# A change to a kernel

A Trainium2 kernel in raw Bass. Each change is traced through the code before it is run; then its result is given, and at the end why.

## The inputs

From the reference program:

~~~python
D_MODEL = 1024
BATCH = 1
SEQ = 128
DEPTH = 2
DEC_BATCH = 1
DEC_SEQ = 512
PAST_LEN = 128
GRID_W = 64
POS_BASE = 10000.0
N_EVEN = (DEPTH + 1) // 2
N_ODD = DEPTH // 2
N_DIR = 2
A_HEADS = 12
A_HEAD_DIM = 64
D_A = A_HEADS * A_HEAD_DIM
DECAY_LORA = 64
AAA_LORA = 64
GATE_LORA = 128
B_GROUPS = 4
B_GROUP_DIM = 64
D_B = B_GROUPS * B_GROUP_DIM
D_C = 512
CONV_WIDTH = 31
D_HEADS = 4
D_HEAD_DIM = 128
D_D = D_HEADS * D_HEAD_DIM
CHUNK = 128
N_EXPERTS = 16
D_EXPERT = 1024
EC_FACTOR = 2
RMS_EPS = 1e-6
LN_EPS = 1e-5
GN_EPS = 64e-5
kernel_name = 'hybrid_rwkv7_fnet_conformer_gmlp_ec_moe_diffusion_step'
~~~

The reference program's inputs, by name, type and shape:

~~~text
x_prompt: float32 [1, 128, 1024]
x_sample: float32 [1, 512, 1024]
state_wkv: float32 [1, 1, 2, 12, 64, 64]
c: float32 [1, 1024]
c_ctx: float32 [1024]
mod_w: float32 [2, 1024, 6144]
mod_b: float32 [2, 6144]
norm_mix: float32 [2, 1024]
norm_ffn: float32 [2, 1024]
final_norm: float32 [1024]
ev_w_in: float32 [1, 1024, 2560]
ev_w_out: float32 [1, 1024, 1024]
ev_mu_rkv: float32 [1, 3, 768]
ev_mu_wag: float32 [1, 3, 1024]
ev_w0: float32 [1, 2, 768]
ev_w1: float32 [1, 2, 1024, 64]
ev_w2: float32 [1, 2, 64, 768]
ev_a0: float32 [1, 2, 768]
ev_a1: float32 [1, 2, 1024, 64]
ev_a2: float32 [1, 2, 64, 768]
ev_g1: float32 [1, 1024, 128]
ev_g2: float32 [1, 128, 768]
ev_k_k: float32 [1, 768]
ev_k_a: float32 [1, 768]
ev_r_k: float32 [1, 12, 64]
ev_gn_w: float32 [1, 768]
ev_gn_b: float32 [1, 768]
od_w_in: float32 [1, 1024, 2048]
od_w_out: float32 [1, 1024, 1024]
od_conv_w: float32 [1, 31, 512]
od_conv_b: float32 [1, 512]
od_cln_g: float32 [1, 512]
od_cln_b: float32 [1, 512]
od_vln_g: float32 [1, 512]
od_vln_b: float32 [1, 512]
od_w_s: float32 [1, 4, 128, 128]
od_b_s: float32 [1, 4, 128]
moe_router: float32 [2, 1024, 16]
moe_router_b: float32 [2, 16]
moe_w_gate: float32 [2, 16, 1024, 1024]
moe_w_up: float32 [2, 16, 1024, 1024]
moe_w_down: float32 [2, 16, 1024, 1024]
~~~

## The kernel

This version passes the check below. Parts that the changes do not touch are left out, as marked.

~~~python
from contextlib import ExitStack, contextmanager
import numpy as np
import concourse.bass as bass
from concourse import mybir
ALU = mybir.AluOpType
ACT = mybir.ActivationFunctionType
AX = mybir.AxisListType
F32 = mybir.dt.float32
F32R = mybir.dt.float32r
U8 = mybir.dt.uint8
U32 = mybir.dt.uint32
P = 128
D = 1024
KC = D // P
NS, NP = 512, 128
T = NS + NP
NT = T // P
ST = NS // P
SEGS = ((0, 0, NS), (1, NS, T))
HP = 6
HD = 64
E = 16
CAPS, CAPP = 2 * NS // E, 2 * NP // E
CAP = CAPS + CAPP
LEVELS = 6
# ... lines 26 to 28 left out
VEC = {}
# ... lines 30 to 35 left out
CST = {}
# ... lines 37 to 49 left out
def build(nc, t):
    ctx = ExitStack()
    with ctx:
        def sb(name, shape, dt=F32):
            return ctx.enter_context(nc.sbuf_tensor(name, shape, dt))
        lasting, passing = {}, {}
        scope = []
        def sem(name):
            if name.startswith(("slab", "act_done", "dve_done", "pool_done", "sp_done", "pe_done", "swdma")):
                if name not in lasting:
                    lasting[name] = ctx.enter_context(nc.semaphore(name))
                return lasting[name]
            if name not in passing:
                passing[name] = scope[-1].enter_context(nc.semaphore(name))
            return passing[name]
# ... lines 65 to 72 left out
        x = sb("x", [P, KC, T])
        h = sb("h", [P, KC, T])
        vec = sb("vec", [P, NVEC])
        cst = sb("cst", [P, NKEEP])
        mod = sb("mod", [P, 2, 6, KC, 2])
        gain = sb("gain", [P, 4, KC, 2])
        mean1024 = sb("mean1024", [P, P])
        mean512 = sb("mean512", [P, P])
# ... lines 81 to 86 stand in the diff
        def pair(q):
            return psf[:, q * 1024:q * 1024 + T]
# ... lines 89 to 95 left out
        def sum_x(pe, k, q=3):
# ... lines 97 to 102 left out
            else:
                pe.drain().then_inc(sem("xsums_ready"), 1)
        def copy_sums(act, q=3):
            act.wait_ge(sem("xsums_ready"), 1).then_inc(sem("xsums_ready"), -1)
            act.activation(h[:, 4], pair(q), ACT.Copy).then_inc(sem("xsums_copied"), 1)
# ... lines 108 to 115 left out
        def V(name, a=0, b=None):
            lo, hi = VEC[name]
            return vec[:, lo + a:(lo + b) if b is not None else hi]
        def C(name):
            lo, hi = CST[name]
            return cst[:, lo:hi] if hi <= NKEEP else work["tables"][:, lo - NKEEP:hi - NKEEP]
        class Carve:
            def __init__(self, at=0):
                self.at = at
                self.area, self.size = work["area"], work["size"]
            def __call__(self, *shape, parts=P):
                n = int(np.prod(shape))
                ap = self.area[0:parts, self.at:self.at + n]
                self.at += n
                assert self.at <= self.size, self.at
                if len(shape) == 1:
                    return ap
                names = "abcde"[:len(shape)]
                kw = {names[i]: shape[i] for i in range(1, len(shape))}
                return ap.rearrange(f"p ({' '.join(names)}) -> p {' '.join(names)}", **kw)
# ... lines 136 to 138 left out
        act_done, dve_done, pool_done, sp_done = (sem(e + "_done") for e in ("act", "dve", "pool", "sp"))
# ... lines 140 to 154 left out
        def expert_memory(layer):
            with ExitStack() as mem:
                def tile(name, shape, dt=F32):
                    work[name] = mem.enter_context(nc.sbuf_tensor(f"{name}_{layer}", shape, dt))
# ... lines 159 to 163 left out
                tile("rows", [P, NT, D])
# ... lines 165 to 195 left out
        def norm(l, n, prefetch=None):
            with stage() as block:
                @block.scalar
                def _(act):
# ... lines 200 to 204 left out
                def _(pe):
# ... lines 206 to 208 left out
                def _(dve):
# ... lines 210 to 213 left out
                    else:
                        dve.wait_ge(sem("spread"), 1).then_inc(sem("spread"), -1)
                        for c in range(KC):
                            dve.scalar_tensor_tensor(h[:, c], x[:, c], V("final", c, c + 1), pair(0), ALU.mult, ALU.mult).then_inc(sem("final_ready"), 1)
                @block.sync
                def _(sp):
# ... lines 220 to 228 left out
        PAIR0 = (NT * 2 * 2 * 4 * P + NT * 2 * 2 * 2 * HD + NT * 2 * 2 * HD, NT * 2 * 2 * 4 * P + NT * 2 * 2 * 2 * HD + NT * 2 * 2 * HD + KC * 3 * P + 2 * P)
# ... lines 230 to 239 left out
        RING, PARTS, EARLY, HERE = 3, 12, 2, 12
        def mod_ring():
            return Carve()(RING, 4, 1024)
        def mod_wide():
            return Carve(RING * 4 * 1024 + 2 * NP)(KC, 62)
        def mod_rows():
            return work["mix"][:, 0:HP].rearrange("p c n -> p (c n)")[:, 0:D]
        def load_mods(sp, n):
            sp.wait_ge(sem("slab_free"), 1).then_inc(sem("slab_free"), -1)
            l, part, k = n // 12, n // 2 % 6, n % 2
# ... lines 250 to 256 stand in the diff
            for b in range(2):
                for q in range(4):
                    last = pe.matmul(ps[32 * q:32 * q + 32, 6 + b], mod_wide()[:, 4 * k + q, 30 - 2 * i:62 - 2 * i], mod_ring()[:, n % RING, q, b * 512:(b + 1) * 512],
                                    start=first, stop=final, tile_position=(0, 32 * q))
# ... lines 261 to 284 stand in the diff
                                        bcast(V(g, 8 * l, 8 * l + 8), 2, 2), ALU.add, ALU.mult).then_inc(dve_done, 1)
            dve.wait_ge(dve_done, 1).then_inc(dve_done, -1)
        def opening():
            mix, lora = work["mix"], work["lora"]
            cv = Carve()
            ring = cv(RING, 4, 1024)
            dfp = cv(2, NP)
            wide = cv(KC, 62)
            th = cv(KC, 2)
            cv = Carve(PAIR0[1])
# ... lines 295 to 306 left out
            with stage() as block:
                @block.sync
                def _(sp):
                    sp.sem_inc(sem("slab_free"), RING)
# ... lines 311 to 314 left out
                    for n in range(HERE):
                        load_mods(sp, n)
# ... lines 317 to 325 left out
                        if n == 11:
# ... lines 327 to 334 stand in the diff
                    pool.memset(mean1024[:, :], 1.0 / D).then_inc(pool_done, 1)
                    pool.memset(mean512[:, :], 1.0 / 512).then_inc(pool_done, 1)
                    pool.memset(ones[:, :], 1.0).then_inc(pool_done, 1)
                    for n, v in enumerate((RMS_EPS, LN_EPS, GN_EPS)):
                        pool.memset(eps[:, n:n + 1], v).then_inc(pool_done, 1)
                    pool.wait_ge(pool_done, 6).then_inc(pool_done, -6)
# ... lines 341 to 343 left out
                    row = C("posrow").rearrange("p (c r) -> p c r", c=4)
                    col = C("poscol").rearrange("p (c w) -> p c w", c=4)
                    for c in range(KC):
                        g = x[:, c, 0:NS].rearrange("p (r w) -> p r w", w=64)
                        pos = bcast(row[:, c], 2, 64) if c < 4 else bcast(col[:, c - 4], 1, 8)
                        pool.tensor_tensor(g, g, pos, ALU.add).then_inc(pool_done, 1)
                        pool.wait_ge(pool_done, 1).then_inc(pool_done, -1)
# ... lines 351 to 353 left out
                    pool.tensor_copy(work["m8"][:, :, :, :].rearrange("p l z n -> p (l z n)"), m32).then_inc(pool_done, 1)
                    pool.wait_ge(pool_done, 1).then_inc(pool_done, -1)
                @block.tensor
                def _(pe):
# ... lines 358 to 387 left out
                    pe.wait_ge(sem("scond"), 1).then_inc(sem("scond"), -1)
# ... lines 389 to 399 left out
                    for c in range(KC):
                        channels(c)
                        if c % 2:
                            mod_slab(pe, 4 + c // 2)
# ... lines 404 to 406 left out
                    mod_slab(pe, 8)
# ... lines 408 to 410 left out
                    mod_slab(pe, 9)
                    mod_slab(pe, 10)
                    along_tokens(1)
                    mod_slab(pe, 11)
                    pe.wait_ge(sem("w1_in"), 16).then_inc(sem("w1_in"), -16)
# ... lines 416 to 421 stand in the diff
                        act.wait_ge(act_done, 1).then_inc(act_done, -1)
                        for name in names:
                            act.sem_inc(sem(name), 1)
                    act.wait_ge(sem("vec_in"), 16).then_inc(sem("vec_in"), -16)
                    act.activation(th, V("cond").rearrange("p (c r) -> p c r", r=2), ACT.Tanh, scale=0.5).then_inc(act_done, 1)
                    done("th")
# ... lines 428 to 432 left out
                    copy_rows(act)
# ... lines 434 to 438 left out
                    for m in range(2):
                        act.activation(ufeat[:, m], pair(1 + m), ACT.Copy).then_inc(act_done, 1)
                    act.wait_ge(act_done, 2).then_inc(act_done, -2)
                    act.sem_inc(sem("u_sbuf"), 1)
                    for tt in range(NT):
                        act.wait_ge(sem("utok_ready"), 1).then_inc(sem("utok_ready"), -1)
                        act.activation(utok[:, tt].rearrange("p m k n -> p (m k n)"), ps[:, tt % 2], ACT.Copy).then_inc(sem("utok_copied"), 1)
# ... lines 446 to 451 stand in the diff
                        done(*(("half_sigmoid",) if s == 2 else ()))
                @block.vector
                def _(dve):
                    def done(n=1):
                        dve.wait_ge(dve_done, n).then_inc(dve_done, -n)
# ... lines 457 to 478 left out
                    dve.wait_ge(sem("th"), 1).then_inc(sem("th"), -1)
                    cond = V("cond").rearrange("p (c r) -> p c r", r=2)
# ... lines 481 to 487 stand in the diff
                    take_gain(dve, 0, 0)
# ... lines 489 to 493 left out
                            prompt(c - 1)
# ... lines 495 to 500 stand in the diff
        def out_weights():
            late = Carve()(3, KC, 256)
            return [Carve(PAIR0[0])(KC, 256)] + [late[:, q] for q in range(3)]
# ... lines 504 to 506 left out
        def out_chunk(pe, m, c, first, last):
            mix = work["mix"]
            for a, b in ((0, NS), (NS, T)):
                mm = pe.matmul(pair(OUT_AT[m])[:, a:b], out_weights()[m // 2][:, c, m % 2 * P:(m % 2 + 1) * P], mix[:, (c + 1) % HP if c < HP else c, a:b], start=first, stop=last)
            return mm
        EARLY_OUT = [c for c in range(KC) if c != HP - 1]
        def even_heads():
            mix, lora, wk = work["mix"], work["lora"], work["area"]
            ca = Carve()
            mat = ca(NT, 2, 2, 4, P)
            xx = ca(NT, 2, 2, 2, HD)
            yw = ca(NT, 2, 2, HD)
# ... lines 519 to 553 left out
            invT = lambda g, z, hh, lo, hi: xx[lo:hi, g, z, 0, hh]
# ... lines 555 to 558 left out
            NZ = LEVELS * NT
# ... lines 560 to 566 left out
            with stage() as block:
                @block.sync
                def _(sp):
# ... lines 570 to 580 left out
                    def load_state(i):
                        sp.dma_start(stin, stv[bass.ds(i, 1)].rearrange("a p z v -> p (a z) v")).then_inc(sem("state_in"), 16)
# ... lines 583 to 591 stand in the diff
                        load_vectors(i + 1)
                        sp.wait_ge(sem("win_free"), 1).then_inc(sem("win_free"), -1)
# ... lines 594 to 599 left out
                        sp.sem_inc(sem("sout_free"), 1)
                        sp.wait_ge(sem("wg_free"), 1).then_inc(sem("wg_free"), -1)
# ... lines 602 to 607 stand in the diff
                    sp.dma_start(outv[HP - 1], sout).then_inc(sem("state_out"), 16)
                    sp.wait_ge(sem("mat_free"), 1).then_inc(sem("mat_free"), -1)
# ... lines 610 to 614 left out
                def _(pe):
                    HALF = ((0, HD), (HD, P))
# ... lines 617 to 667 left out
                    def old_state(j, bank):
                        pe.wait_ge(sem("s0_ready"), 1).then_inc(sem("s0_ready"), -1)
                        for q, (z, tt) in enumerate(steps[j]):
                            pe.matmul(ps[:, bank, q * P:(q + 1) * P], ar[:, z, tt, 0], s0[:, z, tt], start=True, stop=False)
                            for hh in range(2):
                                lo, hi = hh * HD, hh * HD + HD
                                last = pe.matmul(ps[:, bank, q * P + lo:q * P + hi], mat[:, tt, z, hh, 2], vtok[:, tt, lo:hi], start=False, stop=hh == 1)
                        last.then_inc(sem("r_ready"), 1)
                    def heads(following):
                        n = 0
                        for tt in range(NT):
                            for z in range(2):
# ... lines 680 to 686 left out
                                for k, src in enumerate((nb, kp)):
                                    for hh in range(2):
                                        lo, hi = hh * HD, hh * HD + HD
# ... lines 690 to 692 left out
                            if tt == 0:
                                pe.wait_ge(sem("gate_read"), 1).then_inc(sem("gate_read"), -1)
# ... lines 695 to 717 left out
                        def correct(q):
# ... lines 719 to 722 left out
                            for z in range(2):
                                for hh in range(2):
                                    for k, (lo, hi) in enumerate(HALF):
                                        to, te = (lo, hi) if q >= NT else HALF[1 - k]
                                        lhs, rhs = (yw[lo:hi, g, z, hh], invT(g, z, hh, lo, hi)) if q >= NT else (eye64[lo:hi], mat[lo:hi, g, z, hh, 0, lo:hi])
                                        pe.matmul(ps[to:te, zb, slotT(z, hh):slotT(z, hh) + HD], lhs, rhs, start=True, stop=True)
                                    for k, (lo, hi) in enumerate(HALF):
                                        to, te = HALF[1 - k] if q >= NT else (lo, hi)
# ... lines 731 to 733 left out
                        def middle(u):
# ... lines 735 to 737 left out
                            for z in range(2):
                                for hh in range(2):
                                    for k, (lo, hi) in enumerate(HALF):
                                        to, te = HALF[1 - k]
# ... lines 742 to 744 left out
                        def corner_middle(u):
# ... lines 746 to 748 left out
                            for hh in range(2):
                                for z, (lo, hi) in enumerate(HALF):
                                    to, te = HALF[1 - z]
                                    last = pe.matmul(ps[lo:hi, 2 + u % 2, hh * HD:(hh + 1) * HD], mat[lo:hi, g, z, hh, 0, to:te], inv(g, z, hh, lo, hi), start=True, stop=True)
                            last.then_inc(sem("yw_ready"), 1)
                        def corner(g):
                            upto("yw_copied", NZ - NT + g + 1)
                            if g >= 2:
# ... lines 757 to 764 stand in the diff
                            if 0 <= q - 2 < NZ - NT:
                                middle(q - 2)
                            elif q >= 2:
                                corner_middle(q - 2)
                            if q >= NZ:
# ... lines 770 to 775 stand in the diff
                                project(K, 0, (q // 3,))
                        if following:
                            slot_read()
                        for g in range(NT):
                            corner(g)
                            if following and g < 2:
                                a, b = halves[g]
# ... lines 783 to 790 stand in the diff
                        for j, cells in enumerate(steps):
                            if j:
                                old_state(j, 6)
                                if following:
                                    ahead(3 * j)
                                pe.wait_ge(sem("r_copied"), 1).then_inc(sem("r_copied"), -1)
                            for q, (z, tt) in enumerate(cells):
                                for hh in range(2):
                                    lo, hi = hh * HD, hh * HD + HD
                                    last = pe.matmul(ps[:, 7, q * P + lo:q * P + hi], mat[:, tt, z, hh, 0], rs[:, q, lo:hi], start=True, stop=True)
# ... lines 801 to 807 stand in the diff
                                break
                            if j == 1:
                                pe.wait_ge(sem("s_read"), 1).then_inc(sem("s_read"), -1)
                            for q, (z, tt) in enumerate(cells):
# ... lines 812 to 821 stand in the diff
                            if following and tt == NT - 1:
                                last.then_inc(sem("ar_read"), 1)
                            for z in range(2):
                                for hh in range(2):
                                    lo, hi = hh * HD, hh * HD + HD
                                    pe.matmul(pair(3)[lo:hi, tt * P:(tt + 1) * P], us[:, z, tt, lo:hi], mat[:, tt, z, hh, 1], start=False, stop=False)
                                for hh in range(2):
                                    lo, hi = hh * HD, hh * HD + HD
                                    last = pe.matmul(pair(3)[lo:hi, tt * P:(tt + 1) * P], vtok[:, tt, lo:hi], mat[:, tt, z, hh, 3], start=False, stop=z == 1)
                        last.then_inc(sem("y_ready"), 1)
# ... lines 832 to 837 stand in the diff
                        pe.wait_ge(sem("y_sbuf"), 1).then_inc(sem("y_sbuf"), -1)
                        for a, b in halves:
# ... lines 840 to 845 stand in the diff
                                out_chunk(pe, 0, c, c == 0, False)
# ... lines 847 to 874 stand in the diff
                    heads(False)
                @block.scalar
                def _(act):
                    def done(*names):
                        act.wait_ge(act_done, 1).then_inc(act_done, -1)
                        for name in names:
                            act.sem_inc(sem(name), 1)
                    def copy_raw(s):
                        act.wait_ge(sem("e_ready"), 1).then_inc(sem("e_ready"), -1)
                        act.activation(raw[:, place[s]], pair(place[s]), ACT.Copy).then_inc(act_done, 1)
                        done("raw_ready", "e_read")
                    def decay_tanh(z, lw=lw, q=None):
# ... lines 887 to 889 left out
                        act.activation(lw[z], pair(1 - z if q is None else q), ACT.Tanh, scale=0.5, bias=hv[:, 12 + z:13 + z]).then_inc(act_done, 1)
# ... lines 891 to 911 left out
                    def copy_r(j, bank):
                        act.wait_ge(sem("r_ready"), 1).then_inc(sem("r_ready"), -1)
                        n = len(steps[j])
                        act.activation(rs[:, 0:n], ps[:, bank, 0:n * P].rearrange("p (u n) -> p u n", u=n), ACT.Copy).then_inc(act_done, 1)
                        done("r_copied")
                    def copy_gate(*names):
                        act.wait_ge(sem("gate_ready"), 1).then_inc(sem("gate_ready"), -1)
                        act.activation(gate, pair(0), ACT.Copy).then_inc(act_done, 1)
                        done("gate_copied", "wg_free", *names)
                    def copy_bonus():
                        act.wait_ge(sem("bonus_sum"), 1).then_inc(sem("bonus_sum"), -1)
                        act.activation(shf[:, 0], pair(1), ACT.Copy).then_inc(act_done, 1)
# ... lines 924 to 928 left out
                    def heads(following):
                        for tt in range(NT):
                            act.wait_ge(sem("tok_ready"), 1).then_inc(sem("tok_ready"), -1)
                            act.activation(tokm[:, tt].rearrange("p u n -> p (u n)"), ps[:, tt % 2], ACT.Copy).then_inc(act_done, 1)
# ... lines 933 to 936 left out
                            if tt == 1:
                                act.wait_ge(sem("vtok_ready"), 1).then_inc(sem("vtok_ready"), -1)
                                act.activation(vtok.rearrange("p t n -> p (t n)"), pair(1), ACT.Copy).then_inc(act_done, 1)
                                done("vtok_copied")
                        copy_r(0, 1)
                        for u in range(NZ):
                            g, w = u % NT, 4 * HD if u < NZ - NT else 2 * HD
                            act.wait_ge(sem("yw_ready"), 1).then_inc(sem("yw_ready"), -1)
                            act.activation(yw[:, g].rearrange("p z h n -> p (z h n)")[:, 0:w], ps[:, 2 + u % 2, 0:w], ACT.Copy).then_inc(sem("yw_copied"), 1)
                            if u == 3 * KC:
                                act.wait_ge(sem("tail_done"), 1).then_inc(sem("tail_done"), -1)
                                if following:
# ... lines 949 to 956 stand in the diff
                            decay_tanh(0, q=2)
                        for j, cells in enumerate(steps):
                            if j:
                                copy_r(j, 6)
                            if following:
# ... lines 962 to 967 left out
                            act.activation(cells_of(usf, j), ps[:, 7, 0:2 * P].rearrange("p (u n) -> p u n", u=2), ACT.Copy).then_inc(act_done, 1)
                            if j == 0:
                                act.activation(us[:, :, ST], ps[:, 7, 2 * P:4 * P].rearrange("p (u n) -> p u n", u=2), ACT.Copy).then_inc(act_done, 1)
                                act.wait_ge(act_done, 1).then_inc(act_done, -1)
                            done("u_copied")
                            if following:
# ... lines 974 to 976 left out
                                if j == 1:
                                    exps(1)
                                    k_squares()
                                    k_root()
# ... lines 981 to 986 stand in the diff
                        if following:
                            copy_gate("gate_read")
                            copy_bonus()
                        else:
                            copy_gate()
                        act.wait_ge(sem("yc_ready"), 1).then_inc(sem("yc_ready"), -1)
                        act.activation(ysq, yc, ACT.Square).then_inc(act_done, 1)
                        done("ysq_ready")
                        if not following:
# ... lines 996 to 1003 left out
                    copy_raw(Q)
# ... lines 1005 to 1011 stand in the diff
                    act.sem_inc(sem("gate_copied"), 1)
# ... lines 1013 to 1018 left out
                def _(pool):
                    pool.memset(s0, 0.0).then_inc(pool_done, 1)
                    pool.memset(gnv, 0.0).then_inc(pool_done, 1)
                    pool.wait_ge(pool_done, 2).then_inc(pool_done, -2)
                    pool.sem_inc(sem("s0_zero"), 1)
                    with pool.Fori(0, HP) as i:
                        for s in (K, Q, VV):
                            src, out = raw[:, place[s]], shf[:, place[s]]
                            pool.wait_ge(sem("raw_ready"), 1).then_inc(sem("raw_ready"), -1)
                            pool.tensor_tensor(out[:, 1:T - 1], src[:, 0:T - 2], src[:, 2:T], ALU.add).then_inc(pool_done, 1)
                            pool.wait_ge(pool_done, 1).then_inc(pool_done, -1)
                            pool.tensor_copy(out[:, 0:NS + 1:NS], src[:, 1:NS + 2:NS]).then_inc(pool_done, 1)
                            pool.tensor_copy(out[:, NS - 1:T:NP], src[:, NS - 2:T - 1:NP]).then_inc(pool_done, 1)
                            pool.wait_ge(pool_done, 2).then_inc(pool_done, -2)
                            pool.sem_inc(sem("shf_ready"), 1)
                        pool.wait_ge(sem("invT_free"), 1).then_inc(sem("invT_free"), -1)
# ... lines 1035 to 1040 stand in the diff
                        dve.wait_ge(dve_done, n).then_inc(dve_done, -n)
                    def col(name, k=0):
# ... lines 1043 to 1156 left out
                    def old_states():
                        dve.wait_ge(sem("state_in"), 16).then_inc(sem("state_in"), -16)
                        for hh in range(2):
                            lo, hi = hh * HD, hh * HD + HD
# ... lines 1161 to 1167 left out
                    def heads(i, following):
                        n = 0
                        for tt in range(NT):
                            for z in range(2):
                                for hh in range(2):
                                    dve.wait_ge(sem("mat_ready"), 1).then_inc(sem("mat_ready"), -1)
                                    dve.tensor_tensor(mat[:, tt, z, hh].rearrange("p k n -> p (k n)"), ps[:, 4 + (n + 2) % 4], tri[:, z], ALU.mult).then_inc(sem("mat_read"), 1)
# ... lines 1175 to 1178 left out
                        for q in range(NZ):
                            g = q % NT
                            dve.wait_ge(sem("z_ready"), 1).then_inc(sem("z_ready"), -1)
                            dve.copy_predicated(xx[:, g].rearrange("p z k h n -> p z k (h n)"), bcast(lv[:, q // NT], 2, 2),
                                                ps[:, zbank(q):zbank(q) + 2, 0:4 * HD].rearrange("p k (z n) -> p z k n", z=2)).then_inc(sem("x_new") if q < NZ - NT else dve_done, 1)
# ... lines 1184 to 1188 left out
                        for lo, hi in ((0, HD), (HD, P)):
                            for g in range(NT):
                                dve.tensor_copy(mat[lo:hi, g, :, :, 0, lo:hi], xx[P - hi:P - lo, g, :, 0]).then_inc(dve_done, 1)
                        done(2 * NT)
                        dve.sem_inc(sem("blocks_copied"), 1)
                        def advance(j):
# ... lines 1195 to 1203 left out
                            if j == 0:
                                for hh in range(2):
                                    lo, hi = hh * HD, hh * HD + HD
                                    for z in range(2):
                                        dve.tensor_scalar(sout[lo:hi, z], ps[lo:hi, 4, (2 + z) * P + lo:(2 + z) * P + hi], ec[lo:hi, z, ST:ST + 1], None, ALU.mult).then_inc(dve_done, 1)
# ... lines 1209 to 1228 left out
                        if following:
# ... lines 1230 to 1233 left out
                        if not following:
                            for k in range(4):
                                y_rate(k)
# ... lines 1237 to 1242 stand in the diff
                    decay(0)
# ... lines 1244 to 1246 left out
                    features(0)
# ... lines 1248 to 1256 stand in the diff
                        heads(i, True)
                    heads(HP - 1, False)
        def out_proj(l):
            with stage() as block:
                @block.sync
                def _(sp):
                    sp.dma_start(x[:, :, :], t["xsave"].rearrange("(c p) n -> p c n", p=P)).then_inc(sem("x_back"), 16)
                @block.tensor
                def _(pe):
# ... lines 1266 to 1283 left out
                def _(act):
# ... lines 1285 to 1288 left out
                def _(dve):
# ... lines 1290 to 1297 left out
        def norm_route(l, prefetch):
# ... lines 1299 to 1308 left out
            part = cv(T)
            zero = cv(D)
            with stage() as block:
                @block.sync
                def _(sp):
# ... lines 1314 to 1324 left out
                def _(pool):
# ... lines 1326 to 1334 left out
                def _(pe):
# ... lines 1336 to 1375 left out
                def _(act):
# ... lines 1377 to 1390 left out
                def _(dve):
                    def done(n=1):
                        dve.wait_ge(dve_done, n).then_inc(dve_done, -n)
# ... lines 1394 to 1437 left out
        def experts(l):
            raw, wh, wl, xs0, xs1, rows, idx, val = (work[k] for k in (
                "raw", "wh", "wl", "xs0", "xs1", "rows", "idx", "val"))
            ys = rows[0:CAP, 0:2]
            hf = h[:, :, :].rearrange("p c n -> p (c n)")
            hid = hf[0:CAP, 0:D]
            th = hf[0:CAP, D:2 * D]
# ... lines 1445 to 1450 left out
            with stage() as block:
                @block.sync
                def _(sp):
# ... lines 1454 to 1458 left out
                            sp.wait_ge(sem("slab_free"), 1).then_inc(sem("slab_free"), -1)
                            load_raw(sp, l, i, n)
                        for n in range(RAW):
                            sp.wait_ge(sem("slab_free"), 1).then_inc(sem("slab_free"), -1)
                            load_raw(sp, l, i + 1, n)
                    for n in range(RAW, 12):
                        sp.wait_ge(sem("slab_free"), 1).then_inc(sem("slab_free"), -1)
                        load_raw(sp, l, E // 2 - 1, n)
                    sp.wait_ge(sem("slab_free"), RAW).then_inc(sem("slab_free"), -RAW)
# ... lines 1468 to 1471 left out
                def _(pool):
# ... lines 1473 to 1506 left out
                def _(pe):
# ... lines 1508 to 1512 left out
                            pe.sem_inc(sem("slab_free"), 1)
# ... lines 1514 to 1570 left out
                def _(act):
# ... lines 1572 to 1620 left out
                def _(dve):
# ... lines 1622 to 1673 left out
        def odd_mixer():
# ... lines 1675 to 1690 left out
            th = cv(2, T)
# ... lines 1692 to 1698 left out
            turned = lambda q: (q + 1) % 3
# ... lines 1700 to 1703 left out
            with stage() as block:
                @block.sync
                def _(sp):
# ... lines 1707 to 1713 left out
                def _(pe):
# ... lines 1715 to 1752 left out
                    first = take("act"), take("act")
# ... lines 1754 to 1829 left out
                def _(act):
# ... lines 1831 to 1911 left out
                def _(pool):
# ... lines 1913 to 1916 left out
                def _(dve):
# ... lines 1918 to 1936 left out
                    def taps(c, first, last):
                        for k in range(first, last):
                            src = xp[:, c, k:k + WO]
                            to = acc[:, c] if k % 2 == 0 else acc2
# ... lines 1941 to 2032 left out
def _constants():
    p = np.arange(P)
    cst = np.zeros((P, NCST), np.float32)
    def put(name, a):
        lo, hi = CST[name]
# ... lines 2038 to 2056 left out
    put("sel", np.tile(np.eye(32)[:, 0:20], (4, 1)))
# ... lines 2058 to 2067 left out
        both = np.stack([np.cos(a), np.sin(a)], axis=1) / np.sqrt(n * 64.0)
# ... lines 2069 to 2113 left out
~~~

## The check

Each version is built for the chip and then run in the instruction-level simulator with its race detector on. The run must end, and the outputs must be finite and agree with the reference within bounds. A version can fail by a data race, a semaphore race, a deadlock, NaN or inf, wrong values, a read of memory that it has not written, or a refusal by the build. The simulator fills memory that was never written with NaN and refuses most reads of bytes that still belong to an earlier tile.

## Change 1, to the kernel above

~~~diff
--- before.py
+++ after.py
@@ -81,6 +81,7 @@
         ones = sb("ones", [P, P])
         eps = sb("eps", [P, 3])
         tokstat = sb("tokstat", [P, 2, NT])
+        scond = sb("scond", [P, KC, 2])
         work = {}
         ps = ctx.enter_context(nc.psum_tensor("ps", [P, 8, 512], F32))
         psf = ps[:, :, :].rearrange("p b n -> p (b n)")
@@ -250,7 +251,7 @@
             sp.dma_start(mod_ring()[:, n % RING], t["mod_w"][l, k * 512:(k + 1) * 512, part * D:(part + 1) * D].rearrange("(c p) n -> p c n", p=P)).then_inc(sem(f"slab{n % RING}"), 16)
         def mod_slab(pe, n):
             k, i = n % 2, n // 2 - (EARLY if n >= 2 * EARLY else 0)
-            first, final = n in (0, 2 * EARLY), n in (2 * EARLY - 1, 2 * PARTS - 1)
+            first, final = n in (0, 2 * EARLY), n in (2 * EARLY - 1, HERE - 1)
             if n == 2 * EARLY:
                 pe.wait_ge(sem("mod_read"), 1).then_inc(sem("mod_read"), -1)
             pe.wait_ge(sem(f"slab{n % RING}"), 16).then_inc(sem(f"slab{n % RING}"), -16)
@@ -261,24 +262,48 @@
             last.then_inc(sem("slab_free"), 1)
             if final:
                 pe.drain().then_inc(sem("rows_ready"), 1)
-        def mod_turn(pe, parts):
+        def late_slots():
+            hf = h[:, :, :].rearrange("p c n -> p (c n)")
+            return [hf[:, 0:2048].rearrange("p (q n) -> p q n", q=4), hf[:, 2048:4096].rearrange("p (q n) -> p q n", q=4), Carve(PAIR0[0])(4, 512)]
+        def late_rows():
+            return h[:, :, :].rearrange("p c n -> p (c n)")[:, 4096:4096 + D]
+        def late_wide():
+            return Carve(PAIR0[0] + 2048)(KC, 62)
+        LATE = 24
+        def load_late(sp, n):
+            part, k, b = n // 4, n // 2 % 2, n % 2
+            if n >= 3:
+                sp.wait_ge(sem("late_free"), 1).then_inc(sem("late_free"), -1)
+            sp.dma_start(late_slots()[n % 3], t["mod_w"][1, k * 512:(k + 1) * 512, part * D + b * 512:part * D + (b + 1) * 512].rearrange("(c p) n -> p c n", p=P)).then_inc(sem(f"late_in{n % 3}"), 16)
+        def late_mod(pe, n):
+            part, k, b = n // 4, n // 2 % 2, n % 2
+            pe.wait_ge(sem(f"late_in{n % 3}"), 16).then_inc(sem(f"late_in{n % 3}"), -16)
+            for q in range(4):
+                last = pe.matmul(ps[32 * q:32 * q + 32, b], late_wide()[:, 4 * k + q, 30 - 2 * part:62 - 2 * part], late_slots()[n % 3][:, q],
+                                start=n < 2, stop=n >= LATE - 2, tile_position=(0, 32 * q))
+            last.then_inc(sem("late_free"), 1)
+        def mod_turn(pe, parts, rows=None, to=None):
             w = 2 * parts
+            rows = mod_rows() if rows is None else rows
+            to = ps[:, 6] if to is None else to
             pe.wait_ge(sem("rows_copied"), 1).then_inc(sem("rows_copied"), -1)
             for j in range(KC):
-                last = pe.matmul(ps[:, 6, w * j:w * j + w], mod_rows()[:, j * P:(j + 1) * P], C("sel")[:, 0:w], start=True, stop=True)
+                last = pe.matmul(to[:, w * j:w * j + w], rows[:, j * P:(j + 1) * P], C("sel")[:, 0:w], start=True, stop=True)
             last.then_inc(sem("mod_done"), 1)
         def copy_rows(act):
             act.wait_ge(sem("rows_ready"), 1).then_inc(sem("rows_ready"), -1)
             act.activation(mod_rows(), psf[:, 6 * 512:8 * 512], ACT.Copy).then_inc(sem("rows_copied"), 1)
-        def take_mods(dve, a, b):
+        def take_mods(dve, a, b, turned=None):
             dve.wait_ge(sem("mod_done"), 1).then_inc(sem("mod_done"), -1)
             out = mod[:, :, :, :, :].rearrange("p l s j r -> p (l s) j r")[:, a:b]
             bias = V("mod_b").rearrange("p (s j) -> p s j", j=KC)[:, a:b]
-            got = ps[:, 6, 0:2 * KC * (b - a)].rearrange("p (j s r) -> p s j r", j=KC, r=2)
+            turned = ps[:, 6] if turned is None else turned
+            got = turned[:, 0:2 * KC * (b - a)].rearrange("p (j s r) -> p s j r", j=KC, r=2)
             for i in range(b - a):
                 dve.tensor_tensor(out[:, i], got[:, i], bcast(bias[:, i], 2, 2), ALU.add).then_inc(dve_done, 1)
             dve.wait_ge(dve_done, b - a).then_inc(dve_done, a - b)
-            dve.sem_inc(sem("mod_read"), 1)
+            if b < PARTS:
+                dve.sem_inc(sem("mod_read"), 1)
         def take_gain(dve, l, n):
             part, g = ((1, "norm_mix"), (4, "norm_ffn"))[n]
             dve.scalar_tensor_tensor(gain[:, 2 * l + n], mod[:, l, part], 1.0,
@@ -327,8 +352,7 @@
                             sp.wait_ge(sem("x_final"), 1).then_inc(sem("x_final"), -1)
                             sp.dma_start(t["xsave"].rearrange("(c p) n -> p c n", p=P), x[:, :, :]).then_inc(sem("x_saved"), 16)
                     load_pair0(sp)
-                    for n in range(HERE, HERE + RING):
-                        load_mods(sp, n)
+                    sp.wait_ge(sem("slab_free"), RING).then_inc(sem("slab_free"), -RING)
                     sp.wait_ge(sem("x_saved"), 16).then_inc(sem("x_saved"), -16)
                 @block.gpsimd
                 def _(pool):
@@ -416,6 +440,9 @@
                     pe.wait_ge(sem("fourier_read"), 2).then_inc(sem("fourier_read"), -2)
                     for c in range(KC):
                         low_rank(c)
+                        if c == 0:
+                            mod_turn(pe, HERE // 2 - EARLY)
+                    pe.wait_ge(sem("mod_read"), 1).then_inc(sem("mod_read"), -1)
                 @block.scalar
                 def _(act):
                     def done(*names):
@@ -446,6 +473,7 @@
                     for m in range(2):
                         act.wait_ge(sem("fourier_ready"), 1).then_inc(sem("fourier_ready"), -1)
                         act.activation(mix[:, HP + m], pair(1 + m), ACT.Copy).then_inc(sem("fourier_read"), 1)
+                    copy_rows(act)
                     for s in range(3):
                         act.wait_ge(sem("lora_ready"), 1).then_inc(sem("lora_ready"), -1)
                         act.activation(lora[:, s], pair(s), ACT.Copy if s == 1 else ACT.Tanh, scale=(1.0, 1.0, 0.5)[s]).then_inc(act_done, 1)
@@ -481,7 +509,8 @@
                     dve.scalar_tensor_tensor(th, th, 1.0, cond, ALU.add, ALU.mult).then_inc(dve_done, 1)
                     done()
                     dve.tensor_scalar(mod_wide()[:, :, 30:32], th, 0.5, None, ALU.mult).then_inc(dve_done, 1)
-                    done()
+                    dve.tensor_scalar(scond[:, :, :], th, 0.5, None, ALU.mult).then_inc(dve_done, 1)
+                    done(2)
                     dve.sem_inc(sem("scond"), 1)
                     token_rates(dve)
                     take_mods(dve, 0, EARLY)
@@ -495,6 +524,8 @@
                     prompt(KC - 1)
                     for c in range(KC):
                         mixed(c)
+                    take_mods(dve, EARLY, HERE // 2)
+                    take_gain(dve, 0, 1)
                     dve.wait_ge(sem("half_sigmoid"), 1).then_inc(sem("half_sigmoid"), -1)
                     dve.tensor_scalar(lora[:, 2], lora[:, 2], 0.5, 0.5, ALU.mult, ALU.add).then_inc(dve_done, 1)
                     done()
@@ -583,9 +614,6 @@
                     load_vectors(0)
                     load_state(0)
                     load_gate(0)
-                    for n in range(HERE + RING, 2 * PARTS):
-                        load_mods(sp, n)
-                    sp.wait_ge(sem("slab_free"), RING).then_inc(sem("slab_free"), -RING)
                     sp.sem_inc(sem("sout_free"), 1)
                     with sp.Fori(0, HP - 1) as i:
                         sp.wait_ge(sem("hpv_free"), 1).then_inc(sem("hpv_free"), -1)
@@ -602,6 +630,10 @@
                         load_gate(i + 1)
                     sp.wait_ge(sem("hpv_free"), 1).then_inc(sem("hpv_free"), -1)
                     sp.wait_ge(sem("win_free"), 1).then_inc(sem("win_free"), -1)
+                    sp.sem_inc(sem("wide_free"), 1)
+                    for n in range(LATE):
+                        load_late(sp, n)
+                    sp.wait_ge(sem("late_free"), 3).then_inc(sem("late_free"), -3)
                     load_out(sp, 0, t["ev_w_out"])
                     sp.wait_ge(sem("state_free"), 1).then_inc(sem("state_free"), -1)
                     sp.wait_ge(sem("sout_ready"), 1).then_inc(sem("sout_ready"), -1)
@@ -757,8 +789,13 @@
                                 pe.wait_ge(sem("corner_copied"), 1).then_inc(sem("corner_copied"), -1)
                             for hh in range(2):
                                 for z, (lo, hi) in enumerate(HALF):
-                                    last = pe.matmul(ps[lo:hi, g % 2, hh * HD:(hh + 1) * HD], yw[lo:hi, g, 0, hh], invT(g, z, hh, lo, hi), start=True, stop=True)
+                                    last = pe.matmul(ps[lo:hi, (0 if following else 4) + g % 2, hh * HD:(hh + 1) * HD], yw[lo:hi, g, 0, hh], invT(g, z, hh, lo, hi), start=True, stop=True)
                             last.then_inc(sem("corner_ready"), 1)
+                        late = iter(range(LATE))
+                        def late_mods(n):
+                            if not following:
+                                for _ in range(n):
+                                    late_mod(pe, next(late))
                         for q in range(NZ + 2):
                             if q < NZ:
                                 correct(q)
@@ -770,6 +807,10 @@
                                 keep_busy(pe, 5, 1)
                             if q == 2:
                                 pe.wait_ge(sem("r_copied"), 1).then_inc(sem("r_copied"), -1)
+                                if not following:
+                                    pe.wait_ge(sem("wide_ready"), 1).then_inc(sem("wide_ready"), -1)
+                            if q < NZ and q % 3 == 2:
+                                late_mods(2 if q in (5, 14, 23) else 1)
                             if following and q == 2:
                                 take_weights()
                             if following and q % 3 == 2 and q < 3 * KC:
@@ -783,8 +824,10 @@
                                 last = pe.matmul(pair(2)[:, a:b], w2[0:HD, 0], lora[0:HD, 0, a:b], start=True, stop=True)
                                 if g == 1:
                                     last.then_inc(sem("e_ready"), 1)
-                            else:
+                            elif following:
                                 keep_busy(pe, 6, 2)
+                            elif g < 2:
+                                late_mods(1)
                         keep_busy(pe, 6, 2)
                         pe.wait_ge(sem("corner_copied"), 2).then_inc(sem("corner_copied"), -2)
                         pe.wait_ge(sem("blocks_copied"), 1).then_inc(sem("blocks_copied"), -1)
@@ -801,7 +844,8 @@
                             last.then_inc(sem("u_ready"), 1)
                             if following:
                                 ahead(3 * j + 1)
-                            if not following or j == 1:
+                            late_mods(1 if j < ST - 1 else 2)
+                            if following and j == 1:
                                 keep_busy(pe, 5, 3)
                             pe.wait_ge(sem("u_copied"), 1).then_inc(sem("u_copied"), -1)
                             if j == ST - 1:
@@ -812,10 +856,14 @@
                                 pe.matmul(ps[:, 4, q * P:(q + 1) * P], tokm[:, tt, 2 + z], vtok[:, tt], start=True, stop=False)
                                 last = pe.matmul(ps[:, 4, q * P:(q + 1) * P], tokm[:, tt, z], us[:, z, tt], start=False, stop=True)
                             last.then_inc(sem("s_ready"), 1)
-                            if not following or j == 1:
+                            late_mods(2 if j == 0 else 1)
+                            if following and j == 1:
                                 keep_busy(pe, 5, 5)
                             if following:
                                 ahead(3 * j + 2)
+                        if not following:
+                            assert next(late, None) is None
+                            pe.drain().then_inc(sem("rows_ready"), 1)
                         for tt in range(NT):
                             for z in range(2):
                                 last = pe.matmul(pair(3)[:, tt * P:(tt + 1) * P], s0[:, z, tt], ar[:, z, tt, 1], start=z == 0, stop=False)
@@ -832,6 +880,8 @@
                         if following:
                             slot_read()
                         pe.wait_ge(sem("wg_in"), 16).then_inc(sem("wg_in"), -16)
+                        if not following:
+                            pe.wait_ge(sem("rows_read"), 1).then_inc(sem("rows_read"), -1)
                         for a, b in halves:
                             last = pe.matmul(pair(0)[:, a:b], wg, lora[:, 2, a:b], start=True, stop=True)
                         last.then_inc(sem("gate_ready"), 1)
@@ -840,6 +890,7 @@
                             last = pe.matmul(pair(2)[:, a:b], headones, ysb[:, a:b], start=True, stop=True)
                         last.then_inc(sem("ymean_ready"), 1)
                         if not following:
+                            mod_turn(pe, PARTS // 2, late_rows(), ps[:, 1, 256:512])
                             y_variance()
                             pe.wait_ge(sem("slab0"), 16).then_inc(sem("slab0"), -16)
                             for c in EARLY_OUT:
@@ -847,28 +898,18 @@
                             pe.wait_ge(sem("ymean_read"), 1).then_inc(sem("ymean_read"), -1)
                             for c in EARLY_OUT:
                                 out_chunk(pe, 1, c, c == 0, False)
-                    def slabs(a, b):
-                        for n in range(a, b):
-                            mod_slab(pe, n)
                     pe.wait_ge(sem("slab4"), 64).then_inc(sem("slab4"), -64)
                     project(K, 0, range(KC))
                     low_rank(0, 0, 1)
-                    slabs(12, 13)
                     slot_read()
                     low_rank(0, 1, 0)
                     project(Q, 1, (0, 1))
-                    slabs(13, 14)
                     knorm()
                     project(Q, 1, range(2, KC))
-                    slabs(14, 16)
                     project(VV, 0, (0, 1))
                     low_rank(1, 0, 1)
-                    slabs(16, 17)
                     project(VV, 0, range(2, KC))
                     low_rank(1, 1, 1)
-                    slabs(17, 2 * PARTS)
-                    mod_turn(pe, PARTS - EARLY)
-                    pe.wait_ge(sem("mod_read"), 1).then_inc(sem("mod_read"), -1)
                     slot_read()
                     for i in range(HP - 1):
                         heads(True)
@@ -949,8 +990,8 @@
                                     copy_raw(K)
                         for g in range(NT):
                             act.wait_ge(sem("corner_ready"), 1).then_inc(sem("corner_ready"), -1)
-                            act.activation(mat[0:HD, g, 0, :, 0, HD:P], ps[0:HD, g % 2, 0:P].rearrange("p (h n) -> p h n", h=2), ACT.Copy).then_inc(act_done, 1)
-                            act.activation(mat[HD:P, g, 1, :, 0, 0:HD], ps[HD:P, g % 2, 0:P].rearrange("p (h n) -> p h n", h=2), ACT.Copy).then_inc(act_done, 1)
+                            act.activation(mat[0:HD, g, 0, :, 0, HD:P], ps[0:HD, (0 if following else 4) + g % 2, 0:P].rearrange("p (h n) -> p h n", h=2), ACT.Copy).then_inc(act_done, 1)
+                            act.activation(mat[HD:P, g, 1, :, 0, 0:HD], ps[HD:P, (0 if following else 4) + g % 2, 0:P].rearrange("p (h n) -> p h n", h=2), ACT.Copy).then_inc(act_done, 1)
                             act.wait_ge(act_done, 1).then_inc(act_done, -1)
                             done("corner_copied")
                         if following:
@@ -981,6 +1022,10 @@
                                     icl_tanh(0)
                         if following:
                             act.wait_ge(sem("ahead_done"), 1).then_inc(sem("ahead_done"), -1)
+                        else:
+                            act.wait_ge(sem("rows_ready"), 1).then_inc(sem("rows_ready"), -1)
+                            act.activation(late_rows(), psf[:, 0:D], ACT.Copy).then_inc(act_done, 1)
+                            done("rows_copied", "rows_read")
                         act.wait_ge(sem("y_ready"), 1).then_inc(sem("y_ready"), -1)
                         act.activation(ysb, pair(3), ACT.Copy).then_inc(act_done, 1)
                         done("y_sbuf", *(() if following else ("mat_free",)))
@@ -1005,7 +1050,6 @@
                     icl_tanh(0)
                     copy_raw(VV)
                     icl_tanh(1)
-                    copy_rows(act)
                     act.wait_ge(sem("ahead_done"), 1).then_inc(sem("ahead_done"), -1)
                     copy_bonus()
                     act.sem_inc(sem("gate_read"), 1)
@@ -1035,6 +1079,12 @@
                         pool.tensor_copy(xx.rearrange("p g z k h n -> p (g z k h) n"), bcast(eye64, 1, NT * 8)).then_inc(pool_done, 1)
                         pool.wait_ge(pool_done, 1).then_inc(pool_done, -1)
                         pool.sem_inc(sem("invT_reset"), 1)
+                    pool.wait_ge(sem("wide_free"), 1).then_inc(sem("wide_free"), -1)
+                    pool.memset(late_wide(), 0.0).then_inc(pool_done, 1)
+                    pool.wait_ge(pool_done, 1).then_inc(pool_done, -1)
+                    pool.tensor_copy(late_wide()[:, :, 30:32], scond[:, :, :]).then_inc(pool_done, 1)
+                    pool.wait_ge(pool_done, 1).then_inc(pool_done, -1)
+                    pool.sem_inc(sem("wide_ready"), 1)
                 @block.vector
                 def _(dve):
                     def done(n=1):
@@ -1237,6 +1287,9 @@
                             y_scaled()
                             y_shifted()
                             y_gated(slice(0, 1))
+                            take_mods(dve, PARTS // 2, PARTS, ps[:, 1, 256:512])
+                            for n in range(2):
+                                take_gain(dve, 1, n)
                     dve.wait_ge(sem("s0_zero"), 1).then_inc(sem("s0_zero"), -1)
                     vectors()
                     shift(K)
@@ -1248,9 +1301,6 @@
                     shift(VV)
                     features(1)
                     bonus_input()
-                    take_mods(dve, EARLY, PARTS)
-                    for l, n in ((0, 1), (1, 0), (1, 1)):
-                        take_gain(dve, l, n)
                     queries()
                     dve.sem_inc(sem("ymean_read"), 1)
                     for i in range(HP - 1):
~~~

### Trace

1. Hunks in order.
- New SBUF `scond` [P,8,2].
- `mod_slab`: `final` now at n=3 and n=11.
- New `late_slots` (h[0:2048], h[2048:4096], area at PAIR0[0]), `late_rows` (h[4096:5120]), `late_wide` (PAIR0[0]+2048, 496 words), `load_late`, `late_mod` (banks 0, 1; `late_free`, `late_in0..2`); `mod_turn`, `take_mods` take operands; `mod_read` only for b<12.
- Opening SP: loads 12..14 replaced by a wait for `slab_free` 3.
- Opening PE: `mod_turn(pe, 4)` after `low_rank(0)`, final `mod_read` wait. ACT: second `copy_rows`. DVE: writes `scond`, `take_mods(2, 6)`, `take_gain(0, 1)`.
- Heads SP: mod loads removed; `wide_free`, 24 late loads, wait `late_free` 3.
- Heads PE, last pass: corner to banks 4, 5; `late_mods`; `wide_ready`, `rows_ready`, `rows_read`; `mod_turn` into ps[:,1,256:512]. Prologue slabs and turn removed.
- Heads ACT: corner banks; copy of banks 0–1 to `late_rows`; prologue `copy_rows` removed. Pool builds `late_wide`. DVE: `take_mods(6, 12)` and gains at the end.

2. Opening counts. `slab_free`: +3, 12 loads −12, 12 slabs +12, leaving 3 for the new wait. `rows_ready`: n=3 and n=11, two `copy_rows`. `mod_read`: `take_mods(0,2)` consumed at n=4, `take_mods(2,6)` consumed by PE's last wait. `take_mods(6,12)` gives none, and its old consumer went with the prologue. All return to zero.

3. Opening data. Slabs 4..11 have i=0..3, so parts 2..5 land in rows 0..7 of each quadrant; `mod_turn` with w=8 writes 64 columns of bank 6 and `take_mods` reads 2·8·4=64. Bank 6 is copied by ACT before `rows_copied`, which `mod_turn` waits on. `mod_rows()` is mix chunks 0..5, apart from `mix[:, HP + m]`. Its rewrite follows `rows_ready` at n=11, a drain that comes after the first turn's reads.

4. Can the opening cycle? ACT's `copy_rows` needs slab 11, issued before PE's `fourier_read` wait; it precedes the `lora_ready` waits, which come after `low_rank(7)`. PE in `mod_turn` needs only ACT. DVE reaches `take_mods` after `mixed(7)`; `mod_done` needs at most `mixed(0)`, so no loop forms. `low_rank`'s banks are left out; its results are read from `pair(0..2)`, banks 0..5.

5. Late count. q%3==2 below NZ=30 gives 10 points, plus 3 doubles: 13. Corners g=0,1: 15. j=0: 1+2, 18. j=1: 20. j=2: 22. j=3: 2, then `break`: 24, matching `LATE`. `late_free`: 24 increments, 21 waits, 3 left for the closing wait. A slot is refilled only after the last matmul of n−3, and the Trainium skill's "TensorE: Matmul & The Clock Gate" states that matmuls end in program order. Each `late_in` has one DMA in flight.

6. Late arithmetic. n=0: part 0, k=0, bank 0, start; n=1: bank 1, start; n=13: part 3, k=0, b=1, window 24:56, values at columns 6, 7; n=23: part 5, k=1, window 20:52, columns 10, 11. Each q starts its own quadrant. The turn has w=12 ≤ 20 columns of `sel`, 96 columns within 256, and `take_mods` reads 2·8·6=96. `mod` index 6..11 is layer 1, as loaded from `mod_w[1]`.

7. Are banks 0 and 1 free at the first late matmul (q=2)? ACT reads them in the `tokm` copies (tt=4 in bank 0) and `copy_r(0, 1)`; each waits `act_done`, and PE waits `r_copied` at q==2 first. Does anything else write them during the group? `yw` uses 2–3, corners now 4–5, `old_state` 6, u 7, s 4. `zbank` and `keep_busy` are left out. The gate matmul into `pair(0)` waits `rows_read`, sent after ACT's copy completes.

8. Corner in banks 4, 5. `corner(0)` waits `yw_copied` for u=25. DVE reads z banks up to q=29, and those banks are defined in unprinted lines; in the base, 0–1 carry projections and corners, 2–3 `yw`, `keep_busy(pe, 5, …)` sits in this loop, and `ps[:, zbank(q):zbank(q) + 2]` takes two banks. Whether q=28 or 29 overlaps bank 4 cannot be read from the printed lines. The later s matmul into bank 4 follows `corner_copied` 2, so the ACT reads are done.

9. Bank 1, 256:512. `pair(0)` covers bank 0 and bank 1 columns 0:128. After `ymean_ready`, `mod_turn` waits only `rows_copied`, which ACT sent long before. Meanwhile ACT runs `copy_gate()`: `act.activation(gate, pair(0), ACT.Copy)`, after the `ysb` copy. Sequence: ACT copies `ysb`, sends `y_sbuf`, then starts `copy_gate` at once, reading banks 0 and 1 on all partitions. PE, released by `y_sbuf`, issues two ymean matmuls, then the eight turn matmuls into bank 1. Nothing from `gate_copied` or `gate_read` is waited between them in the printed lines. The bytes differ (0:128 against 256:512), but the Trainium skill's "PSUM — Partial Sum Buffer" states that two engines on one bank and quadrant collide even on disjoint columns. This pair is unordered on every schedule.

10. After the turn. `out_chunk(pe, 0, …)` writes `pair(OUT_AT[0])`, unprinted; `y_variance` precedes it. DVE's `take_mods` read of bank 1 sends no semaphore when b=12, so an `OUT_AT` of 0 for `out_chunk` 0 or 1 would race with it; in the base the chunk must also follow `copy_gate`, through `y_variance`'s wait on `ysq_ready`, which ACT sends after `copy_gate`. That wait comes after `mod_turn`, which confirms that the only printed order on the gate copy arrives too late for the turn.

11. SBUF reuse. `h` slots and PAIR0[0] are loaded after `hpv_free` and `win_free`; the readers of `h` in this stage are left out. `late_wide` is zeroed, then columns 30:32 come from `scond`, written in the opening, with `pool_done` waits between. `load_out(sp, 0)` overwrites PAIR0[0] (2048 words) only after `late_free` 3. Pool reaches `wide_free` after its last `invT_free`; if DVE sends that after the final z loop, PE's wait at q=2 would cycle, but the sender is unprinted.

12. Weighing. Counts, shapes and values close. The printed lines show PE writing bank 1 with no order against ACT's read of `pair(0)`, the same bank, on every schedule. Corner banks and `invT_free` stay open but unproven. The expected first failure is a PSUM bank conflict reported as a data race.

Verdict before the run: it fails with a data race (chance of passing: 40 in 100).

### Result

The version failed with a data race.

~~~text
PsumBankConflict: PSUM bank conflict (core 0): Activation READ(ps) and the earlier PE WRITE(ps) both use PSUM bank 1, partitions 0-31, and nothing orders them: the earlier instruction is PE instruction #6248 and engine Activation is only synchronized with PE instructions through #6238.
Prior Instruction I-7568 :  PE Matmult out=[dt.float32@ps_set+852:[[4096, 128], [1, 12]]] in=[dt.float32@tables_0_set+1632:[[1652, 128], [1, 12]], dt.float32@h_set+4992:[[5120, 128], [1, 128]]] start_tensor_calc=True stop_tensor_calc=True tile_size=(128, 128) tile_position=(0, 0)  update:S[mod_done]++1
Current Instruction I-9004 : ACT Activation out=[dt.float32@x_set+1920:[[5120, 128], [1, 640]]] in=[dt.float32@ps_set:[[4096, 128], [1, 640]], 0, 1, 0] func=ActivationFunctionType.Copy  update:S[act_done]++1
~~~

## Trying a fix

Step 9 found this fault. PE #6248 starts at `ps_set+852`, 768 + 7·12, so it is the eighth matmul of `mod_turn` in bank 1. ACT's `copy_gate()` reads 640 columns from bank 0 on. The turn must wait for that copy; step 10's possible overwrite needs `mod_read` too.

~~~diff
--- before.py
+++ after.py
@@ -303,6 +303,5 @@
                 dve.tensor_tensor(out[:, i], got[:, i], bcast(bias[:, i], 2, 2), ALU.add).then_inc(dve_done, 1)
             dve.wait_ge(dve_done, b - a).then_inc(dve_done, a - b)
-            if b < PARTS:
-                dve.sem_inc(sem("mod_read"), 1)
+            dve.sem_inc(sem("mod_read"), 1)
         def take_gain(dve, l, n):
             part, g = ((1, "norm_mix"), (4, "norm_ffn"))[n]
@@ -891,6 +890,8 @@
                         last.then_inc(sem("ymean_ready"), 1)
                         if not following:
+                            pe.wait_ge(sem("gate_read"), 1).then_inc(sem("gate_read"), -1)
                             mod_turn(pe, PARTS // 2, late_rows(), ps[:, 1, 256:512])
                             y_variance()
+                            pe.wait_ge(sem("mod_read"), 1).then_inc(sem("mod_read"), -1)
                             pe.wait_ge(sem("slab0"), 16).then_inc(sem("slab0"), -16)
                             for c in EARLY_OUT:
@@ -1034,5 +1035,5 @@
                             copy_bonus()
                         else:
-                            copy_gate()
+                            copy_gate("gate_read")
                         act.wait_ge(sem("yc_ready"), 1).then_inc(sem("yc_ready"), -1)
                         act.activation(ysq, yc, ACT.Square).then_inc(act_done, 1)
~~~

`gate_read` follows the completed gate copy, so the turn is ordered after it. Six heads' first waits take the initial count and five copies; the new wait takes the sixth. `mod_read` also balances, and holds the output chunks until DVE has read bank 1. DVE likely needs nothing from PE after `y_variance`, so no cycle is expected. Unprinted uses of `h`, or values never yet compared, could still hide a fault; passing is likelier than not. Chance of passing: 77 in 100.

The patched version passed the check.

The run confirms that the `gate_read` wait closes the conflict and that its counts and those of `mod_read` balance in the simulator; the patched version was not run on a chip. The `mod_read` wait rests on the unprinted `OUT_AT`: "needs `mod_read` too" is a guess that no run tested alone. The printed lines do not show whether it is needed. It is if `out_chunk` 0 or 1 writes `pair(0)`, which reaches bank 1, and nothing else orders that write after the read in `take_mods`; otherwise it is order that this fault does not call for.

## Why change 1 failed

The deciding rule is in the Trainium skill's "PSUM — Partial Sum Buffer": two engines must be kept apart per bank and quadrant, not per address. In the kernel before the change, `copy_gate()` also ran unheld beside PE, but PE's next printed writes went to `pair(2)`, and no turn entered bank 1. On a chip, that page gives a collision error and mostly wrong reads when the two overlap in time.

The trace in hindsight. Step 3 overstates one range: `mod_rows()` is only the first 1024 words of `mix` chunks 0..5, that is chunk 0 and part of chunk 1; its conclusion holds. Step 9 decided the case and holds.

Step 10's wait of `y_variance` on `ysq_ready` is not printed and was a guess, so step 10 is wrong to call it "the only printed order on the gate copy". Its second suspicion, `take_mods` reading PSUM with no semaphore sent at b=12, depends on the unprinted `OUT_AT`. The patched version orders that read by `mod_read`, so its pass does not show whether the suspicion was right.

Steps 4, 7, 8 and 11 rested on left-out lines (`low_rank`, `zbank`, `keep_busy`, `invT_free`). The patched version keeps those parts, which settles the doubts on corner banks and on a cycle for the simulator only.

To carry over. When a change places a new matmul output in a PSUM bank, even in unused columns, list every ScalarE or VectorE access whose range reaches that bank in a quadrant that the output touches, such as a 640-word view spilling into the next bank. Then find the wait, direct or through other engines, that orders each against the matmul.
